# A change to a kernel

A Trainium2 kernel in raw Bass. Each change is traced through the code before it is run; then its result is given, and at the end why.

## The inputs

From the reference program:

~~~python
D_MODEL = 1024
BATCH = 1
SEQ = 1024
DEPTH = 2
CHUNK = 64
HEAD_DIM = 64
N_HEADS_A = 8
N_HEADS_B = 8
D_A = N_HEADS_A * HEAD_DIM
D_B = N_HEADS_B * HEAD_DIM
D_MIX = D_A + D_B
IN_COLS = 2 * D_A + 3 * D_B
GMLP_BLOCK = 128
ATT_LEFT_CHUNKS = 8
ATT_BAND = (ATT_LEFT_CHUNKS + 1) * CHUNK
REL_CLIP = 128
N_REL = 2 * REL_CLIP + 1
CONV_WIDTH = 31
D_CONV = D_MODEL
D_FF = ((-(-8 * D_MODEL // 3)) + 255) // 256 * 256
N_EVEN = (DEPTH + 1) // 2
N_ODD = DEPTH // 2
EPS = 1e-6
NEG_INF = -1e30
kernel_name = "hybrid_gmlp_relattn_conformerconv_encoder"
_drawn_inputs = setup_inputs
def setup_inputs(seed: int = 0) -> dict:
    key = jax.random.key(seed)
    ks = jax.random.split(key, 24)
    f32 = jnp.float32
    nrm = lambda k, shape, scale: jax.random.normal(k, shape, f32) * scale
    return {
        "x": nrm(ks[0], (BATCH, SEQ, D_MODEL), 1.0),
        "w_in": nrm(ks[1], (N_EVEN, D_MODEL, IN_COLS), D_MODEL ** -0.5),
        "w_out": nrm(ks[2], (N_EVEN, D_MIX, D_MODEL), D_MIX ** -0.5),
        "a_ln_g": 1.0 + nrm(ks[3], (N_EVEN, D_A), 0.05),
        "a_ln_b": nrm(ks[4], (N_EVEN, D_A), 0.02),
        "a_ws": nrm(ks[5], (N_EVEN, N_HEADS_A, GMLP_BLOCK, GMLP_BLOCK), GMLP_BLOCK ** -0.5),
        "a_bs": 1.0 + nrm(ks[6], (N_EVEN, N_HEADS_A, GMLP_BLOCK), 0.1),
        "b_rel": nrm(ks[7], (N_EVEN, N_HEADS_B, N_REL), 0.2),
        "c_w1": nrm(ks[8], (N_ODD, D_MODEL, 2 * D_CONV), D_MODEL ** -0.5),
        "c_b1": nrm(ks[9], (N_ODD, 2 * D_CONV), 0.02),
        "c_dw": nrm(ks[10], (N_ODD, CONV_WIDTH, D_CONV), CONV_WIDTH ** -0.5),
        "c_bdw": nrm(ks[11], (N_ODD, D_CONV), 0.02),
        "c_ln_g": 1.0 + nrm(ks[12], (N_ODD, D_CONV), 0.05),
        "c_ln_b": nrm(ks[13], (N_ODD, D_CONV), 0.02),
        "c_w2": nrm(ks[14], (N_ODD, D_CONV, D_MODEL), D_CONV ** -0.5),
        "c_b2": nrm(ks[15], (N_ODD, D_MODEL), 0.02),
        "g_mix": 1.0 + nrm(ks[16], (DEPTH, D_MODEL), 0.05),
        "g_ffn": 1.0 + nrm(ks[17], (DEPTH, D_MODEL), 0.05),
        "f_wg": nrm(ks[18], (DEPTH, D_MODEL, D_FF), D_MODEL ** -0.5),
        "f_wu": nrm(ks[19], (DEPTH, D_MODEL, D_FF), D_MODEL ** -0.5),
        "f_wd": nrm(ks[20], (DEPTH, D_FF, D_MODEL), D_FF ** -0.5),
        "g_final": 1.0 + nrm(ks[21], (D_MODEL,), 0.05),
    }
def setup_inputs(seed=0):
    import zlib
    import numpy as np
    out = dict(_drawn_inputs(seed))
    spreads = {}
    factors = {'a_ln_g': 2.973,
     'a_ln_b': 7.28,
     'b_rel': 4.524,
     'c_b1': 5.29,
     'c_bdw': 3.173,
     'c_ln_b': 6.085,
     'c_b2': 3.855,
     'c_ln_g': 2.754}
    for name, (base, spread) in spreads.items():
        noise = np.random.default_rng([zlib.crc32(name.encode()), seed]).standard_normal(out[name].shape)
        drawn = base * np.exp(spread * noise) if base else spread * noise
        out[name] = __import__('jax').numpy.asarray(drawn.astype(out[name].dtype))
    for name, factor in factors.items():
        out[name] = (out[name] * factor).astype(out[name].dtype)
    return out
~~~

## The kernel

This version passes the check below. Parts that the changes do not touch are left out, as marked.

~~~python
from contextlib import ExitStack
import concourse.bass as bass
from concourse import mybir
F32 = mybir.dt.float32
F32R = mybir.dt.float32r
ALU = mybir.AluOpType
ACT = mybir.ActivationFunctionType
AX = mybir.AxisListType
P = 128
T = 1024
D = 1024
NT = D // P
HALF = 512
HEADS = 8
HD = 64
D_FF = 2816
FT = D_FF // P
GROUPS = (8, 8, 6)
CONV_W = 31
PAD = CONV_W - 1
POOL_TAPS = (0, 8) + (10,) * (NT - 3) + (7,)
PE_TAPS = (0,) * (NT - 2) + (12, 10)
EPS = 1e-6
NEG = -1e30
QUAD = 4
PAIR = 2
BAND = 640
SKEW = 256
EXT = 384
PROBS = 4
UNITS = 16
AHEAD = 4
FILL = (4, 4, 4, 4, 4, 4, 3, 3, 2) + (0,) * 7
HALF_ENDS = (1, 3, 5, 8)
DMA_RING = 1024
SBUF_FREE = DMA_RING + 128
IN_CHUNKS = 20
PRE_CHUNKS = 14
COLS = {}
# ... lines 40 to 44 left out
N_COLS = _at
def build(nc, x, w_in, w_out, w_ws, b_bs, ln_g, ln_b, rel_ext, rel_far, per_channel, w_c1, w_c2, w_gu, w_dn, out):
    ctx = ExitStack()
    with ctx:
        K = 1024
        X0, PH, PL, RAW, WH, WL, RS, CON, ARENA = (SBUF_FREE + n for n in (
            0, 32 * K, 64 * K, 96 * K, 112 * K, 120 * K, 128 * K, 132 * K, 132 * K + 3328))
        QH, QL, TMP = ARENA, ARENA + 32 * K, ARENA + 64 * K
        def at(name, shape, offset, dt=F32):
            return nc.alloc_sbuf_tensor_at(name, shape, dt, offset=offset)
        xt = at("xt", [P, NT, T], X0)
        p_hi = at("p_hi", [P, NT, T], PH, F32R)
        p_lo = at("p_lo", [P, NT, T], PL, F32R)
        q_hi = at("q_hi", [P, NT, T], QH, F32R)
# ... lines 59 to 69 left out
        assert N_COLS * 4 <= 1536
        au = at("au", [P, 8, T], QH)
        vb_tok = at("vb_tok", [P, 8, 512], QH)
        vb = at("vb", [P, 4, T], QL)
# ... lines 74 to 83 left out
        k_next = at("k_next", [P, T], QL + 12 * K)
        yb = at("yb", [P, 3, T], QL)
        probs_t = at("probs_t", [P, BAND], TMP + 20 * K)
        skew_fix = at("skew_fix", [P, 2, SKEW], TMP + 8 * K)
# ... lines 88 to 102 left out
        ps = nc.alloc_psum_tensor("ps", [P, 8, HALF], F32)
        def pair(j):
            return ps[:, 2 * j:2 * j + 2, :].rearrange("p a n -> p (a n)")
        rel_rows = nc.dram_tensor("rel_rows", (P, HEADS * EXT), F32, kind="Internal").ap()
        def sem(name):
            return nc.alloc_semaphore(name)
# ... lines 109 to 119 left out
        ln_stats, ln_var_ready, ln_root, va_step = sem("ln_stats"), sem("ln_var_ready"), sem("ln_root"), sem("va_step")
        gates_done, gates_evacuated, ya_ready = sem("gates_done"), sem("gates_evacuated"), sem("ya_ready")
        mix_hi_ready, mix_ready, mix_last_ready = sem("mix_hi_ready"), sem("mix_ready"), sem("mix_last_ready")
        qk_fixed, v_fixed, skew_fixed, yb_taken = sem("qk_fixed"), sem("v_fixed"), sem("skew_fixed"), sem("yb_taken")
        half_done, half_taken = sem("half_done"), sem("half_taken")
        scores_done, near_biased, near_ready = sem("scores_done"), sem("near_biased"), sem("near_ready")
        shift_ready, exp_done, prob_step, probs_ready = sem("shift_ready"), sem("exp_done"), sem("prob_step"), sem("probs_ready")
        probs_turned, probs_t_ready, pv_done = sem("probs_turned"), sem("probs_t_ready"), sem("pv_done")
        yb_hi_ready, skew_masked, mask_set = sem("yb_hi_ready"), sem("skew_masked"), sem("mask_set")
        silu_done, product_ready, act_hi_ready, act_ready = sem("silu_done"), sem("product_ready"), sem("act_hi_ready"), sem("act_ready")
        sigmoid_done, tap_done, z_cleared = sem("sigmoid_done"), sem("tap_done"), sem("z_cleared")
# ... lines 131 to 137 left out
        def before(n, counts):
            return sum(counts[:n]) if type(n) is int else n * counts[2] + (sum(counts[:2]) - 2 * counts[2])
        def scaled_before(n):
            return before(n, POOL_TAPS)
        def folded_before(n):
            return before(n, [max(taps - 1, 0) for taps in POOL_TAPS])
        VE_TAPS = [CONV_W - a - b for a, b in zip(POOL_TAPS, PE_TAPS)]
        def taps_before(n):
            return before(n, [taps + 1 for taps in VE_TAPS])
        def conv_pairs(body, pe_like):
            body(0)
            with pe_like.Fori(1, NT // 2 - 1) as i:
                body(i)
            body(NT // 2 - 1)
        def keys(t):
            tiles = min(t + 1, 5)
            near = min(tiles, 2) * P
            return tiles, near, tiles * P - near
        def place(m, u):
            t = u // 2
            return (9 - t if type(m) is int and m == 3 and u >= 4 else t), u % 2
        START = 1
        c_out = IN_CHUNKS
# ... lines 161 to 178 left out
        def _(sp):
            def load_pairs(c0, first, pairs, src):
                with sp.Fori(first, pairs) as r:
                    i = sp.snap(r)
                    for j in range(PAIR):
                        sp.wait_ge(w_lo_ready, i * PAIR + (c0 + j - 1))
                        s = src(i, j)
                        sp.dma_start(raw[:, j, 0:s.shape[-1]], s).then_inc(raw_loaded[j], 16)
# ... lines 187 to 200 left out
            sp.dma_start(rel_rows, bass.AP(tensor=rel_ext.tensor, offset=0, ap=[[0, P], [1, HEADS * EXT]])).then_inc(rel_spread, 16)
            load_pairs(0, 2, PRE_CHUNKS // PAIR, lambda i, j: w_in[i * PAIR + j])
            sp.wait_ge(rel_spread, 16)
            sp.wait_ge(gates_done, 4)
            sp.wait_ge(va_step, 24)
            sp.dma_start(skew[:, :, :], bass.AP(tensor=rel_rows.tensor, offset=P - 1, ap=[[HEADS * EXT - 1, P], [EXT, HEADS], [1, SKEW]])
                         ).then_inc(skew_loaded, 16)
            load_pairs(0, PRE_CHUNKS // PAIR, IN_CHUNKS // PAIR, lambda i, j: w_in[i * PAIR + j])
            load_pairs(c_out, 0, NT // PAIR, lambda i, j: w_out[i * PAIR + j])
            for layer in range(2):
# ... lines 211 to 221 left out
        def _(pool):
# ... lines 223 to 230 left out
            def low(c, s):
                pool.wait_ge(w_hi_ready, c + 1)
                pool.tensor_tensor(w_lo[:, s, :], raw[:, s, :], w_hi[:, s, :].bitcast(F32), ALU.subtract).then_inc(w_lo_ready, 1)
            def split_low(first, last):
                with pool.Fori(first, last) as i:
                    for j in range(PAIR):
                        low(i * PAIR + j, j)
            split_low(0, (IN_CHUNKS + 2) // PAIR)
            for n in range(NT - 1):
                pool.wait_ge(mix_hi_ready, n + 1)
                y = au[:, 4 + n, :] if n < 4 else yb[:, n - 4, :]
                pool.tensor_tensor(p_lo[:, n, :], y, p_hi[:, n, :].bitcast(F32), ALU.subtract).then_inc(mix_ready, 1)
            split_low((IN_CHUNKS + 2) // PAIR, (c_conv + 6) // PAIR)
            def conv_sums(i):
                for e in range(2):
                    n = i * 2 + e
                    peeled = type(n) is int
                    taps = POOL_TAPS[n + 1 if peeled and n + 1 < NT else 2]
                    acc = pool_sum[(e + 1) % 2]
                    splits = not peeled or n + 2 < NT - 0 and n < NT - 2
                    for k in range(1, taps if not (peeled and n + 1 >= NT) else 0):
                        if splits and k in (taps // 3, 2 * taps // 3):
                            low(n * 2 + (c_conv + 6 + (0 if k == taps // 3 else 1)), 0 if k == taps // 3 else 1)
                        if k == 1:
# ... lines 255 to 266 left out
            for n in range(1, NT, 2):
                pool.wait_ge(s_hi_ready, n + 1)
                pool.tensor_tensor(p_lo[:, n, :], silus[n % 4][:, :], p_hi[:, n, :].bitcast(F32), ALU.subtract).then_inc(s_odd_ready, 1)
            split_low((c_conv + 18) // PAIR, chunks // PAIR)
        @block.tensor
        def _(pe):
            def product(j, k, m_hi, m_lo, tiles, bank, halves=(0, 1)):
                hi, lo = (w[:, j % 2, k * P:(k + 1) * P] for w in (w_hi, w_lo))
                for n, (w, m) in enumerate(((hi, m_hi), (hi, m_lo), (lo, m_hi))):
                    for half in halves:
                        last = pe.matmul(ps[:, bank(half), :], w, m[:, k, half * HALF:(half + 1) * HALF],
                                         start=(k == 0 and n == 0), stop=(k == tiles - 1 and n == 2))
                return last
            def chunk(c, j, m_hi, m_lo, tiles, ready=None, free=None):
                pe.wait_ge(w_lo_ready, c + 1)
                if type(c) is not int or c >= QUAD:
                    pe.wait_ge(evacuated, c - 3)
                if free is not None:
                    pe.wait_ge(*free)
                for k in range(tiles):
                    if ready is not None:
                        pe.wait_ge(*ready(k))
                    last = product(j, k, m_hi, m_lo, tiles, lambda half: 2 * j + half)
                last.then_inc(gemm_done, 1)
            def quad(c, m_hi, m_lo, tiles, ready=None, free=None, stats=None):
                after = 1 if stats == 0 else 0
                for j in range(QUAD):
                    if j == 3 and stats is not None:
                        pe.wait_ge(root_ready, stats + 1)
                    chunk(c + j, j, m_hi, m_lo, tiles, ready if j == 0 else None, free(j) if free else None)
                    if j == after and stats is not None:
                        norm_stats(stats)
            def quads(c0, n, m_hi, m_lo, tiles, ready, stats=None):
                first = 0
                if stats is not None:
                    quad(c0, m_hi, m_lo, tiles, ready, stats=stats)
                    first = 1
                with pe.Fori(first, n) as i:
                    quad(i * QUAD + c0, m_hi, m_lo, tiles, ready)
            def norm_stats(k):
                pe.wait_ge(sum_added, 9 * (k + 1))
                for half in range(2):
                    last = pe.matmul(ps[:, 6 + half, :], ones[:, :], sumsq[:, half * HALF:(half + 1) * HALF], start=True, stop=True)
                last.then_inc(stats_done, 1)
            def h_of(k):
                return lambda t: (h_ready, NT * k + t + 1)
            def sum_columns(tile):
                for b in range(8):
                    last = pe.matmul(ps[:, 6, b:b + 1], tile[:, b * P:(b + 1) * P], ones[:, 0:1], start=True, stop=True)
                last.then_inc(column_sums, 1)
            def spread(r):
                for b in range(8):
                    pe.wait_ge(column_step, r * 9 + b + 2)
                    last = pe.matmul(ps[:, 4 + b // 4, (b % 4) * P:(b % 4 + 1) * P], ones[:, :], diagonals[:, b, :], start=True, stop=True)
                last.then_inc(rows_ready, 1)
            pe.sem_inc(pv_done, START)
            pe.sem_inc(probs_turned, PROBS)
            pe.wait_ge(consts_set, 1)
            quads(0, 2, p_hi, p_lo, NT, h_of(0), stats=0)
            pe.wait_ge(ident_set, 2)
            pe.wait_ge(gelu_done, 4)
            pe.wait_ge(evacuated, 8)
            for b in range(8):
                for m in range(4):
                    last = pe.transpose(ps[:, b, m * P:(m + 1) * P], au[:, m, b * P:(b + 1) * P], ident[:, :])
                last.then_inc(va_turned, 1)
            quad(8, p_hi, p_lo, NT, free=lambda j: (va_copied, 2 * j + 2))
            pe.wait_ge(va_step, 24)
            pe.wait_ge(ws_masked, 1)
            for m in range(4):
                pe.wait_ge(evacuated, 9 + m)
                for b in range(8):
                    for hh in range(2):
                        h = 2 * m + hh
                        last = pe.matmul(ps[64 * hh:64 * hh + 64, 2 * m + b // 4, (b % 4) * P:(b % 4 + 1) * P],
                                         va_tok[:, b, h * HD:(h + 1) * HD], ws[:, h, :], start=True, stop=True)
                last.then_inc(gates_done, 1)
            for j in range(2):
                chunk(12 + j, j, p_hi, p_lo, NT, free=(gates_evacuated, j + 1))
            for n, b in enumerate((4, 5, 6, 7, 0, 1, 2, 3)):
                if n == 0:
                    pe.wait_ge(gates_evacuated, 4)
                elif n >= 4:
                    pe.wait_ge(evacuated, 13 + b // 2)
                for m in range(4):
                    last = pe.transpose(ps[:, b, m * P:(m + 1) * P], vb[:, m, b * P:(b + 1) * P], ident[:, :])
                last.then_inc(vb_turned, 1)
            pe.wait_ge(mask_set, 2)
            pe.wait_ge(vb_copied, 8)
            def scores(m, u):
                t, hh = place(m, u)
                rows = slice(64 * hh, 64 * hh + 64)
                tiles, near, farther = keys(t)
                k0 = (t + 1 - tiles) * P
                if type(m) is not int or m > 0:
                    if u == 0:
                        pe.wait_ge(qk_fixed, m * 4 + 2)
                    if u == (4 if type(m) is int and m == 3 else 6):
                        pe.wait_ge(qk_fixed, m * 4 + 4)
                if type(m) is not int or m * UNITS + u >= 2:
# ... lines 367 to 375 left out
            def turn(m, u):
                pe.wait_ge(probs_ready, m * UNITS + (u + 1))
                pe.wait_ge(probs_t_ready, START + m * UNITS + u)
                for k in range(keys(place(m, u)[0])[0]):
                    last = pe.transpose(ps[:, 4 + k // 4, (k % 4) * P:(k % 4 + 1) * P], probs[:, u % PROBS, k * P:(k + 1) * P], ident[:, :])
                last.then_inc(probs_turned, 1)
            def values(m, u, final):
                t, hh = place(m, u)
                tiles = keys(t)[0]
                b0 = t + 1 - tiles
                pe.wait_ge(probs_t_ready, START + m * UNITS + (u + 1))
                if u == 0:
                    pe.wait_ge(v_fixed, m * 2 + 1)
                if u == (4 if type(m) is int and m == 3 else 6):
                    pe.wait_ge(v_fixed, m * 2 + 2)
                if hh == 0 and final and u >= 2:
                    pe.wait_ge(mix_last_ready, u // 2)
                elif hh == 0:
                    pe.wait_ge(yb_taken, m * 8 + (u // 2 + 1))
                for k in range(tiles):
                    last = pe.matmul(ps[64 * hh:64 * hh + 64, 6, 0:P], v_fix[:, b0 + k, 64 * hh:64 * hh + 64],
                                     probs_t[:, k * P:(k + 1) * P], start=(k == 0), stop=(k == tiles - 1))
                last.then_inc(pv_done, 1)
            def heads(m, final):
                filled = 0
                for s in range(UNITS):
                    if not final:
                        for _ in range(FILL[s]):
                            n, k = filled // NT, filled % NT
                            j, half = n // 2, n % 2
                            if k == 0:
                                pe.wait_ge(half_taken, START + m * 4 + n)
                                pe.wait_ge(w_lo_ready, m * 2 + (PRE_CHUNKS + j + 1))
                            last = product(j, k, p_hi, p_lo, NT, lambda _: 7, (half,))
                            if k == NT - 1:
                                last.then_inc(half_done, 1)
                            filled += 1
                    values(m, s, final)
                    if s + 1 < UNITS:
                        turn(m, s + 1)
                    elif not final:
                        turn(m + 1, 0)
                    if s + AHEAD < UNITS:
                        scores(m, s + AHEAD)
                    elif not final:
                        scores(m + 1, s + AHEAD - UNITS)
            for u in range(AHEAD):
                scores(0, u)
            turn(0, 0)
            with pe.Fori(0, 3) as m:
                heads(m, False)
            heads(3, True)
            pe.sem_inc(gemm_done, IN_CHUNKS - PRE_CHUNKS)
            quad(c_out, p_hi, p_lo, NT, lambda k: (mix_last_ready, 8) if k == NT - 1 else (mix_ready, k + 1))
            quad(c_out + QUAD, p_hi, p_lo, NT)
            for layer in range(2):
                if layer == 1:
                    def conv_chunk(c, j, ready=None):
                        pe.wait_ge(w_lo_ready, c + 1)
                        pe.wait_ge(evacuated, c - 1)
                        for k in range(NT):
                            if ready is not None:
                                pe.wait_ge(*ready(k))
                            last = product(j, k, q_hi, q_lo, NT, lambda half: 2 * j + half)
                        last.then_inc(gemm_done, 1)
                    def conv_total(n, first=False, last=False):
                        pe.wait_ge(tap_done, START + taps_before(n + 1))
                        for half in range(2):
                            step = pe.matmul(ps[:, half, :], ones[:, :], y[:, n, half * HALF:(half + 1) * HALF], start=first, stop=last)
                        if last:
                            step.then_inc(cln_sums, 1)
# ... lines 447 to 451 left out
                    def conv_step(i):
                        for e in range(2):
                            n = i * 2 + e
                            peeled = type(n) is int
                            if not peeled or n + 2 < NT:
                                conv_chunk(n * 2 + (c_conv + 4), 0)
                            if not peeled or n + 2 < NT:
                                conv_chunk(n * 2 + (c_conv + 5), 1)
                    conv_pairs(conv_step, pe)
                    def conv_taps(n, into):
                        e, taps = n % 2, PE_TAPS[n]
                        pe.wait_ge(evacuated, c_conv + 2 * (NT - 1) + into + 1)
                        pe.wait_ge(z_ready, START + n + 1)
                        pe.wait_ge(diagonals_set, sum(PE_TAPS[:n + 1]))
                        for k in range(taps):
                            for half in range(2):
                                at_z = VE_TAPS[n] + k + half * HALF
                                last = pe.matmul(ps[:, 2 * into + half, :], tap_diagonals[e][:, k, :], z_pad[e][:, at_z:at_z + HALF],
                                                 start=(k == 0), stop=(k == taps - 1))
                        last.then_inc(pe_taps_done, 1)
# ... lines 472 to 479 left out
                    spread(0)
                    quads(c_proj, 2, p_hi, p_lo, NT, lambda k: ((s_even_ready, s_odd_ready)[k % 2], k // 2 + 1))
                done = FT * layer
                for n, (c_up, c_dn, g, f0) in enumerate(ffn_at[layer]):
                    norm = 1 + 2 * layer
                    quads(c_up, 2 * g // QUAD, q_hi, q_lo, NT, h_of(norm), stats=norm if n == 0 else None)
                    base = done + f0
                    quads(c_dn, 2, p_hi, p_lo, g, lambda k: (act_ready, START + base + k + 1))
            pe.wait_ge(sum_added, 9 * 5)
            sum_columns(sumsq[:, :])
            spread(1)
        @block.scalar
        def _(se):
            def apart():
                se.wait_ge(eps_set, 1)
            def split_ahead(c, j, read=None):
                s = j % PAIR
                if type(c) is int and c + 2 >= chunks:
                    return
                q = c + (2 - s)
                se.wait_ge(raw_loaded[s], q * 8 + 16)
                if type(c) is not int or c >= 0:
                    se.wait_ge(*(read or (gemm_done, c + 1)))
                se.activation(w_hi[:, s, :], raw[:, s, :], ACT.Copy).then_inc(w_hi_ready, 1)
            def quads(c0, n, work=None, tail=False):
                def body(i, c):
                    for j in range(QUAD):
                        split_ahead(c + j, j)
                        if work is not None:
                            work(i, j, c + j)
                with se.Fori(0, n - 1 if tail else n) as i:
                    body(i, i * QUAD + c0)
                if tail:
                    body(n - 1, (n - 1) * QUAD + c0)
            def prepare(k, n, gain, hi, split=True, square_too=True):
                if not square_too:
                    se.activation(hi[:, n, :], xt[:, n, :], ACT.Copy, scale=gain).then_inc(h_hi_ready, 1)
                    return
                se.wait_ge(sum_added, n + (9 * k + 1))
                if type(n) is not int:
                    apart()
                if split:
                    se.activation(hi[:, n, :], xt[:, n, :], ACT.Copy, scale=gain).then_inc(h_hi_ready, 1)
                se.activation(square[:, :], xt[:, n, :], ACT.Square).then_inc(squared, 1)
            def root_of_columns(r):
                se.wait_ge(column_sums, r + 1)
                se.activation(small[:, 32:40], ps[:, 6, 0:8], ACT.Sqrt, bias=eps, scale=1.0 / D).then_inc(column_root, 1)
            def root(k):
                se.wait_ge(stats_done, k + 1)
                se.activation(rstd[:, :], pair(3), ACT.Sqrt, bias=eps, scale=1.0 / D).then_inc(root_ready, 1)
            def gain(name, n):
                return chan[:, bass.ds(n + COLS[name], 1)]
            se.sem_inc(exp_done, START)
            se.sem_inc(probs_t_ready, START)
            split_ahead(-2, 0)
            se.wait_ge(chan_loaded, 16)
            for n in range(NT):
                se.wait_ge(x_loaded[n], 16)
                prepare(0, n, gain("g_mix", n), p_hi, square_too=False)
                if n == 3:
                    split_ahead(-1, 1)
            for n in range(NT):
                if n:
                    se.wait_ge(sum_added, n)
                se.activation((square, rstd)[n % 2][:, :], xt[:, n, :], ACT.Square).then_inc(squared, 1)
                if n == 4:
                    split_ahead(0, 0)
            se.wait_ge(sum_added, 9)
            se.wait_ge(eps_set, 1)
            root(0)
            split_ahead(1, 1)
            def gelu(i, j, c):
                se.wait_ge(evacuated, c + 1)
                tile = au[:, i * QUAD + j, :]
                apart()
                se.activation(tile, tile, ACT.Gelu_apprx_tanh).then_inc(gelu_done, 1)
            for j in range(QUAD):
                if j >= 2:
                    split_ahead(j, j)
                gelu(0, j, j)
            for j in range(QUAD):
                split_ahead(QUAD + j, j)
                gelu(1, j, QUAD + j)
            for b in range(8):
                se.wait_ge(va_turned, b + 1)
                se.activation(va_tok[:, b, :], ps[:, b, :], ACT.Copy).then_inc(va_copied, 1)
            se.wait_ge(ln_stats, 16)
            se.activation(small[:, 32:40], small[:, 16:32].rearrange("p (b s) -> p b s", s=2)[:, :, 1], ACT.Sqrt, bias=eps
                          ).then_inc(ln_root, 1)
            quads(8, 1)
            for j in range(2):
                split_ahead(12 + j, j)
            for n, b in enumerate((4, 5, 6, 7, 0, 1, 2, 3)):
                se.wait_ge(vb_turned, n + 1)
                se.activation(vb_tok[:, b, :], ps[:, b, :], ACT.Copy).then_inc(vb_copied, 1)
            def exps(m, u):
                tiles, near, farther = keys(place(m, u)[0])
                s = 40 + 8 * (u % 2)
                se.wait_ge(probs_turned, m * UNITS + (u + 1))
                se.wait_ge(shift_ready, m * UNITS + (u + 1))
                se.activation(probs[:, u % PROBS, 0:tiles * P], pair(u % 2)[:, HALF - farther:HALF + near], ACT.Exp,
                              bias=small[:, s + 2:s + 3], accum_out=small[:, s + 3:s + 4]).then_inc(exp_done, 1)
            def copy_turned(m, u):
                n = keys(place(m, u)[0])[0] * P
                se.wait_ge(probs_turned, m * UNITS + (u + 1 + PROBS))
                se.wait_ge(pv_done, START + m * UNITS + u)
                se.activation(probs_t[:, 0:n], pair(2)[:, 0:n], ACT.Copy).then_inc(probs_t_ready, 1)
            def y_high(t):
                se.wait_ge(pv_done, START + 3 * UNITS + (2 * t + 2))
                t = place(3, 2 * t)[0]
                se.activation(p_hi[:, 7, t * P:(t + 1) * P], ps[:, 6, 0:P], ACT.Copy).then_inc(yb_hi_ready, 1)
            def heads(m, final):
                for s in range(UNITS):
                    if final and s % 2:
                        y_high(s // 2)
                    if s + 1 < UNITS:
                        copy_turned(m, s + 1)
                    elif not final:
                        copy_turned(m + 1, 0)
                    if s + AHEAD < UNITS:
                        exps(m, s + AHEAD)
                    elif not final:
                        exps(m + 1, s + AHEAD - UNITS)
                    if not final and s in (4, 9):
                        j = s // 9
                        split_ahead(m * 2 + (PRE_CHUNKS + j), j, (half_done, m * 4 + (2 * j + 2)))
                    if final and s % 2 and s // 2 < 7:
                        n = s // 2
                        se.wait_ge(ya_ready, 4)
                        se.wait_ge(half_done, 12)
                        se.wait_ge(yb_taken, START + 3 * 8)
                        se.activation(p_hi[:, n, :], au[:, 4 + n, :] if n < 4 else yb[:, n - 4, :], ACT.Copy).then_inc(mix_hi_ready, 1)
            for u in range(AHEAD):
                exps(0, u)
            copy_turned(0, 0)
            with se.Fori(0, 3) as m:
                heads(m, False)
            heads(3, True)
            def down(k, name, hi):
                def work(i, j, c):
                    se.wait_ge(evacuated, c + 1)
                    n = i * QUAD + j
                    prepare(k, n, gain(name, n + (8 if name == "g_mix" or k == 3 else 0)), hi, split=k < 4)
                return work
            quads(c_out, 2, down(1, "g_ffn", q_hi))
            for layer in range(2):
                if layer == 1:
                    root(2)
                    def sigmoid(n):
                        se.wait_ge(evacuated, n * 2 + (c_conv + 2))
                        se.wait_ge(z_ready, START + n)
                        if type(n) is not int:
                            apart()
                        se.activation(act[:, :], up[:, :], ACT.Sigmoid, bias=gain("c_b1", n + 8)).then_inc(sigmoid_done, 1)
                    def scale_taps(n, first, last, taps):
                        for k in range(first, last):
                            slot = scaled[k % 3]
                            if k == 0:
                                se.wait_ge(z_ready, START + n + 1)
                            if k < 3:
                                if type(n) is not int or n > 1:
                                    se.wait_ge(tap_folded, folded_before(n))
                            else:
                                se.wait_ge(tap_folded, folded_before(n) + (max(k - 4, 0) + 1))
                            if type(n) is not int:
                                apart()
                            weight = chan[:, bass.ds(n * CONV_W + (COLS["c_dw"] + CONV_W - taps + k), 1)]
                            at_z = CONV_W - taps + k
                            z = z_pad[scale_taps.parity][:, at_z:at_z + T]
                            if k == 0:
                                se.activation(slot[:, :], z, ACT.Identity, scale=weight, bias=gain("c_bdw", n)).then_inc(tap_scaled, 1)
                            else:
                                se.activation(slot[:, :], z, ACT.Copy, scale=weight).then_inc(tap_scaled, 1)
                    split_ahead(c_conv, 0)
                    for n in range(NT - 2, NT):
                        for k in range(PE_TAPS[n]):
                            tap = COLS["c_dw"] + n * CONV_W + VE_TAPS[n] + k
                            se.activation(tap_diagonals[n % 2][:, k, :], ident[:, :], ACT.Copy, scale=chan[:, tap:tap + 1]
                                          ).then_inc(diagonals_set, 1)
                    split_ahead(c_conv + 1, 1)
                    sigmoid(0)
                    split_ahead(c_conv + 2, 0)
                    split_ahead(c_conv + 3, 1)
                    sigmoid(1)
                    def conv_step(i):
                        for e in range(2):
# ... lines 666 to 668 left out
                            more = not peeled or n + 2 < NT
                            if peeled and n + 1 >= NT:
                                continue
                            taps = POOL_TAPS[n + 1 if peeled else 2]
                            cuts = (0, taps // 3 + 1, 2 * taps // 3 + 1, taps)
                            for part in range(3):
                                scale_taps(n + 1, cuts[part], cuts[part + 1], taps)
                                if more and part < 2:
                                    split_ahead(n * 2 + (c_conv + 4 + part), part)
                            if more:
                                sigmoid(n + 2)
# ... lines 680 to 684 left out
                    for n in range(NT):
# ... lines 686 to 688 left out
                        se.wait_ge(cln_silu, n + 1)
                        se.activation(p_hi[:, n, :], buf[:, :], ACT.Copy).then_inc(s_hi_ready, 1)
                    quads(c_proj, 2, down(3, "g_ffn", q_hi))
                norm = 1 + 2 * layer
                root(norm)
                for n, (c_up, c_dn, g, f0) in enumerate(ffn_at[layer]):
                    base = FT * layer + f0
                    def inner(i, j, c):
                        f = i * 2 + (base + j // 2)
                        if j % 2 == 0:
                            se.wait_ge(evacuated, c + 1)
                            se.wait_ge(product_ready, START + f)
                            se.activation(act[:, :], gate[:, :], ACT.Silu).then_inc(silu_done, 1)
                        else:
                            se.wait_ge(product_ready, START + f + 1)
                            apart()
                            se.activation(p_hi[:, i * 2 + j // 2, :], up[:, :], ACT.Copy).then_inc(act_hi_ready, 1)
                    quads(c_up, 2 * g // QUAD, inner)
                    last = n == len(GROUPS) - 1
                    work = down(2 + 2 * layer, "g_mix", q_hi) if last else None
                    quads(c_dn, 2, work, tail=last and layer == 1)
            root_of_columns(1)
        @block.vector
        def _(ve):
            def evacuate(c, j, dst, factor=None):
                ve.wait_ge(gemm_done, c + 1)
                if factor is None:
                    ve.tensor_tensor(dst, pair(j), rstd[:, :], ALU.mult).then_inc(evacuated, 1)
                else:
                    ve.scalar_tensor_tensor(out=dst, in0=pair(j), scalar=factor, in1=rstd[:, :], op0=ALU.mult, op1=ALU.mult
                                            ).then_inc(evacuated, 1)
            def quads(c0, n, work):
                with ve.Fori(0, n) as i:
                    for j in range(QUAD):
                        work(i, j, i * QUAD + (c0 + j))
            def clear_sum(k):
                if k:
                    ve.wait_ge(stats_done, k)
                ve.memset(sumsq[:, :], 0.0).then_inc(sum_added, 1)
            def low_part(k, n, gain, hi, lo):
                ve.wait_ge(h_hi_ready, n + (NT * k + 1))
                ve.scalar_tensor_tensor(out=lo[:, n, :], in0=xt[:, n, :], scalar=gain, in1=hi[:, n, :].bitcast(F32),
                                        op0=ALU.mult, op1=ALU.subtract).then_inc(h_ready, 1)
            def add_square(k, n):
                ve.wait_ge(squared, n + (NT * k + 1))
                ve.wait_ge(sum_added, n + (9 * k + 1))
                added = rstd if k == 0 and n % 2 else square
                ve.tensor_tensor(sumsq[:, :], sumsq[:, :], added[:, :], ALU.add).then_inc(sum_added, 1)
            def invert(k):
                ve.wait_ge(root_ready, k + 1)
                ve.reciprocal(rstd[:, :], rstd[:, :]).then_inc(rstd_ready, 1)
                ve.wait_ge(rstd_ready, k + 1)
            def invert_columns(r):
                ve.wait_ge(column_root, r + 1)
                ve.reciprocal(small[:, 32:40], small[:, 32:40]).then_inc(column_step, 1)
                ve.wait_ge(column_step, r * 9 + 1)
                for b in range(8):
                    ve.tensor_scalar(diagonals[:, b, :], ident[:, :], small[:, 32 + b:33 + b], None, ALU.mult).then_inc(column_step, 1)
                ve.wait_ge(rows_ready, r + 1)
            def gain(name, n):
                return chan[:, bass.ds(n + COLS[name], 1)]
            for counted in (product_ready, act_ready, tap_done, z_ready):
                ve.sem_inc(counted, START)
            ve.sem_inc(yb_taken, START)
            ve.sem_inc(half_taken, START)
            ve.sem_inc(qk_fixed, 4)
            clear_sum(0)
            ve.wait_ge(chan_loaded, 16)
            for n in range(NT):
                ve.wait_ge(x_loaded[n], 16)
                low_part(0, n, gain("g_mix", n), p_hi, p_lo)
            for n in range(NT):
                add_square(0, n)
            ve.wait_ge(tables_loaded, 16 * 6)
            ve.memset(ws[64:P, :, 0:64], 0.0).then_inc(ws_masked, 1)
            invert(0)
            quads(0, 2, lambda i, j, c: evacuate(c, j, au[:, i * QUAD + j, :]))
            for b in range(8):
                ve.wait_ge(va_copied, b + 1)
# ... lines 768 to 786 left out
            for m in range(4):
# ... lines 788 to 793 left out
                ve.wait_ge(gelu_done, 8)
                ve.tensor_tensor(au[:, 4 + m, :], buf[:, :], au[:, 4 + m, :], ALU.mult).then_inc(ya_ready, 1)
            evacuate(12, 0, q_fix[:, :], float(HD) ** -0.5)
            ve.wait_ge(skew_loaded, 16)
# ... lines 798 to 806 left out
            def maxima(m, u):
                t, hh = place(m, u)
                tiles, near, farther = keys(t)
                s = 40 + 8 * (u % 2)
# ... lines 811 to 821 left out
            def shift(m, u):
                s = 40 + 8 * (u % 2)
                ve.wait_ge(near_ready, m * UNITS + (u + 1))
                if u >= 4:
                    ve.tensor_scalar(small[:, s + 2:s + 3], small[:, s:s + 1], small[:, s + 1:s + 2], -1.0, ALU.max, ALU.mult
                                     ).then_inc(shift_ready, 1)
                else:
                    ve.tensor_scalar(small[:, s + 2:s + 3], small[:, s + 1:s + 2], -1.0, None, ALU.mult).then_inc(shift_ready, 1)
            def invert_sum(m, u):
                s = 40 + 8 * (u % 2)
                ve.wait_ge(exp_done, START + m * UNITS + (u + 1))
                ve.reciprocal(small[:, s + 4:s + 5], small[:, s + 3:s + 4]).then_inc(prob_step, 1)
            def normalise(m, u):
                s = 40 + 8 * (u % 2)
                n = keys(place(m, u)[0])[0] * P
                ve.wait_ge(prob_step, m * UNITS + (u + 1))
                ve.tensor_scalar(probs[:, u % PROBS, 0:n], probs[:, u % PROBS, 0:n], small[:, s + 4:s + 5], None, ALU.mult
                                 ).then_inc(probs_ready, 1)
            def softmax(m, u, more=True):
                at_m, at_u = (m, u) if u < UNITS else (m + 1, u - UNITS)
                before = (m, u - 1) if u - 1 < UNITS else (m + 1, u - 1 - UNITS)
                if more:
                    maxima(at_m, at_u)
                if u >= 1:
                    invert_sum(*before)
                if more:
                    shift(at_m, at_u)
                if u >= 1:
                    normalise(*before)
            def copy_v(m, first, last):
                ve.tensor_copy(v_fix[:, first:last, :], vb_tok[:, first:last, bass.ds(m * P, P)] if type(m) is not int else
                               vb_tok[:, first:last, m * P:(m + 1) * P]).then_inc(v_fixed, 1)
            def heads(m, final):
                for s in range(UNITS):
                    u = s + AHEAD
                    if s % 2:
                        t = place(m, s)[0]
                        cols = slice(t * P, (t + 1) * P)
                        if final:
                            ve.wait_ge(yb_hi_ready, s // 2 + 1)
                            ve.tensor_tensor(p_lo[:, 7, cols], ps[:, 6, 0:P], p_hi[:, 7, cols].bitcast(F32), ALU.subtract
                                             ).then_inc(mix_last_ready, 1)
                        else:
                            ve.wait_ge(pv_done, START + m * UNITS + (s + 1))
                            ve.tensor_scalar(yb[:, m, cols], ps[:, 6, 0:P], 1.0, None, ALU.mult).then_inc(yb_taken, 1)
                    if not final and s in HALF_ENDS:
                        n = HALF_ENDS.index(s)
                        cols = slice(n % 2 * HALF, (n % 2 + 1) * HALF)
                        ve.wait_ge(half_done, m * 4 + (n + 1))
                        if n == 0:
                            ve.wait_ge(qk_fixed, m * 4 + 4)
                        if n < 2:
                            ve.scalar_tensor_tensor(out=q_next[:, cols], in0=ps[:, 7, :], scalar=float(HD) ** -0.5, in1=rstd[:, cols],
                                                    op0=ALU.mult, op1=ALU.mult).then_inc(half_taken, 1)
                        else:
                            ve.tensor_tensor(k_next[:, cols], ps[:, 7, :], rstd[:, cols], ALU.mult).then_inc(half_taken, 1)
                    if u <= UNITS or not final:
                        softmax(m, u, not final or u < UNITS)
                    if final:
                        continue
                    if s == 10:
                        ve.wait_ge(half_taken, START + m * 4 + 4)
                        ve.wait_ge(scores_done, m * UNITS + 14)
                        ve.tensor_copy(q_fix[:, 0:7 * P], q_next[:, 0:7 * P]).then_inc(qk_fixed, 1)
                        ve.tensor_copy(k_fix[:, 0:3 * P], k_next[:, 0:3 * P]).then_inc(qk_fixed, 1)
                    if s == 11:
                        ve.wait_ge(scores_done, m * UNITS + 16)
                        ve.tensor_copy(q_fix[:, 7 * P:T], q_next[:, 7 * P:T]).then_inc(qk_fixed, 1)
                        ve.tensor_copy(k_fix[:, 3 * P:T], k_next[:, 3 * P:T]).then_inc(qk_fixed, 1)
                        ve.wait_ge(near_ready, m * UNITS + 16)
                        ve.tensor_copy(skew_fix[:, :, :], skew[:, bass.ds(m * 2 + 2, 2), :]).then_inc(skew_fixed, 1)
                        ve.wait_ge(skew_fixed, m + 2)
                    if s == 14:
                        ve.wait_ge(pv_done, START + m * UNITS + 14)
                        copy_v(m + 1, 0, 3)
                    if s == 15:
                        ve.wait_ge(pv_done, START + m * UNITS + 16)
                        copy_v(m + 1, 3, 8)
            for u in range(AHEAD):
                softmax(0, u)
                if u == 1:
                    ve.wait_ge(vb_copied, 8)
                    copy_v(0, 0, 3)
                    copy_v(0, 3, 8)
            with ve.Fori(0, 3) as m:
                heads(m, False)
            heads(3, True)
            def down(k, name, bias=None):
                def work(i, j, c):
                    n = i * QUAD + j
                    ve.wait_ge(gemm_done, c + 1)
                    if bias is None:
                        ve.tensor_tensor(xt[:, n, :], pair(j), xt[:, n, :], ALU.add).then_inc(evacuated, 1)
                    else:
                        ve.scalar_tensor_tensor(out=xt[:, n, :], in0=pair(j), scalar=gain(bias, n), in1=xt[:, n, :],
                                                op0=ALU.add, op1=ALU.add).then_inc(evacuated, 1)
                    if k is not None:
                        ve.wait_ge(evacuated, c + 1)
                        if k < 4:
                            low_part(k, n, gain(name, n + (8 if name == "g_mix" or k == 3 else 0)), q_hi, q_lo)
                        add_square(k, n)
                return work
            ve.sem_inc(evacuated, IN_CHUNKS - PRE_CHUNKS)
            clear_sum(1)
            quads(c_out, 2, down(1, "g_ffn"))
            for layer in range(2):
                if layer == 1:
# ... lines 929 to 932 left out
                    def make_z(n, parity):
                        ve.wait_ge(sigmoid_done, n + 1)
                        ve.scalar_tensor_tensor(out=z_pad[parity][:, PAD:PAD + T], in0=gate[:, :], scalar=gain("c_b1", n), in1=act[:, :],
                                                op0=ALU.add, op1=ALU.mult).then_inc(z_ready, 1)
                    def take(n, j, again=True):
                        if j == 0 and (type(n) is not int or n > 0):
                            ve.wait_ge(z_ready, START + n)
                        evacuate(n * 2 + (c_conv + j), j, (gate, up)[j][:, :])
# ... lines 941 to 943 left out
                    def conv_step(i):
                        for e in range(2):
                            n = i * 2 + e
                            peeled = type(n) is int
                            first = peeled and n == 0
                            taps = VE_TAPS[n if peeled else 2]
                            done = START + taps_before(n)
                            ahead = {}
                            if first:
                                ahead = {6: lambda: take(1, 0), 15: lambda: (take(1, 1), make_z(1, 1)),
                                         20: lambda: take(2, 0), 29: lambda: take(2, 1)}
                            elif not peeled or n + 2 < NT:
                                ahead = {4: lambda: take(n + 2, 0), taps - 4: lambda: take(n + 2, 1)}
                            sums, z = (pair(2), pair(3)), z_pad[e]
                            for k in range(taps):
# ... lines 959 to 961 left out
                                if k == 0:
                                    ve.wait_ge(z_ready, START + n + 1)
                                if k == 0 and first:
                                    ve.tensor_scalar(total, taken, weight, gain("c_bdw", n), ALU.mult, ALU.add).then_inc(tap_done, 1)
                                elif k == 0:
                                    ve.wait_ge(tap_folded, folded_before(n + 1))
                                    ve.scalar_tensor_tensor(out=total, in0=taken, scalar=weight, in1=pool_sum[e][:, :], op0=ALU.mult,
                                                            op1=ALU.add).then_inc(tap_done, 1)
                                elif k == 1 and peeled and PE_TAPS[n]:
                                    ve.wait_ge(pe_taps_done, n - (NT - 3))
                                    ve.scalar_tensor_tensor(out=total, in0=taken, scalar=weight, in1=pair(e), op0=ALU.mult,
                                                            op1=ALU.add).then_inc(tap_done, 1)
                                elif k == 1:
                                    ve.tensor_scalar(total, taken, weight, None, ALU.mult).then_inc(tap_done, 1)
                                else:
                                    leaves = k % 2 and k + 2 >= taps
                                    ve.scalar_tensor_tensor(out=y[:, n, :] if leaves else total, in0=taken, scalar=weight, in1=total, op0=ALU.mult,
                                                            op1=ALU.add).then_inc(tap_done, 1)
# ... lines 980 to 1000 left out
                    def conv_low(n):
                        ve.wait_ge(s_hi_ready, n + 1)
                        ve.tensor_tensor(p_lo[:, n, :], silus[n % 4][:, :], p_hi[:, n, :].bitcast(F32), ALU.subtract).then_inc(s_even_ready, 1)
                    for n in range(NT):
                        if n >= 3 and n % 2:
                            conv_low(n - 3)
                        if n >= 4 and n % 2:
                            ve.wait_ge(s_odd_ready, (n - 4) // 2 + 1)
                        elif n >= 4:
                            ve.wait_ge(s_even_ready, (n - 4) // 2 + 1)
                        ve.tensor_tensor(silus[n % 4][:, :], y[:, n, :], pair(2), ALU.mult).then_inc(cln_scaled, 1)
# ... lines 1012 to 1018 left out
                for n, (c_up, c_dn, g, f0) in enumerate(ffn_at[layer]):
                    base = FT * layer + f0
                    def inner(i, j, c):
# ... lines 1022 to 1031 left out
                        k = i * 2 + j // 2
                        ve.tensor_tensor(p_lo[:, k, :], up[:, :], p_hi[:, k, :].bitcast(F32), ALU.subtract).then_inc(act_ready, 1)
                    quads(c_up, 2 * g // QUAD, inner)
                    last = n == len(GROUPS) - 1
# ... lines 1036 to 1040 left out
def kernel(x, w_in, w_out, a_ln_g, a_ln_b, a_ws, a_bs, b_rel, c_w1, c_b1, c_dw, c_bdw, c_ln_g, c_ln_b, c_w2, c_b2,
# ... lines 1042 to 1046 left out
    def by_chunk(w):
        w = np.asarray(w)
        k, n = w.shape
        return w.reshape(k // P, P, n // P, P).transpose(2, 1, 0, 3).reshape(n // P, P, k)
    def by_partition(v):
        v = np.asarray(v)
        return v.reshape(-1, P).T
# ... lines 1054 to 1077 left out
    args = {k: nc.dram_tensor(f"in_{k}", v.shape, mb.dt.from_np(v.dtype), kind="ExternalInput").ap() for k, v in arrays.items()}
    args["out"] = nc.dram_tensor("out", (NT, P, T), mb.dt.float32, kind="ExternalOutput").ap()
# ... lines 1080 to 1083 left out
~~~

## The check

Each version is built for the chip and then run in the instruction-level simulator with its race detector on. The run must end, and the outputs must be finite and agree with the reference within bounds. A version can fail by a data race, a semaphore race, a deadlock, NaN or inf, wrong values, a read of memory that it has not written, or a refusal by the build. The simulator fills memory that was never written with NaN and refuses most reads of bytes that still belong to an earlier tile. The race detector takes semaphore waits and drains, with what follows from them, as order. Queue order serves between TensorE's matmuls and transposes, except in the row-tile case below; on another engine it does not order a compute instruction's write after an earlier compute instruction's read, whatever the distance. It also counts as data races, when nothing orders them, two engines on one PSUM bank and 32-partition quadrant, reads included; two matmuls from different row tiles of one tiling mode into one bank and quadrant; and two Pool instructions in which different Q7 cores both read or both write the same 16 partitions, the cores being counted from each operand's start partition. A wait on an engine's compute instruction covers its earlier compute instructions. Most reads of SBUF or PSUM bytes last written under another tensor's name are refused, padding included.

## Change 1, to the kernel above

~~~diff
--- before.py
+++ after.py
@@ -603,12 +603,6 @@
                     if not final and s in (4, 9):
                         j = s // 9
                         split_ahead(m * 2 + (PRE_CHUNKS + j), j, (half_done, m * 4 + (2 * j + 2)))
-                    if final and s % 2 and s // 2 < 7:
-                        n = s // 2
-                        se.wait_ge(ya_ready, 4)
-                        se.wait_ge(half_done, 12)
-                        se.wait_ge(yb_taken, START + 3 * 8)
-                        se.activation(p_hi[:, n, :], au[:, 4 + n, :] if n < 4 else yb[:, n - 4, :], ACT.Copy).then_inc(mix_hi_ready, 1)
             for u in range(AHEAD):
                 exps(0, u)
             copy_turned(0, 0)
@@ -877,6 +871,12 @@
                             ve.tensor_tensor(k_next[:, cols], ps[:, 7, :], rstd[:, cols], ALU.mult).then_inc(half_taken, 1)
                     if u <= UNITS or not final:
                         softmax(m, u, not final or u < UNITS)
+                    if final and s % 2 and s // 2 < 7:
+                        n = s // 2
+                        ve.wait_ge(half_done, 12)
+                        ve.wait_ge(ya_ready, 4)
+                        ve.wait_ge(yb_taken, START + 3 * 8)
+                        ve.tensor_copy(p_hi[:, n, :], au[:, 4 + n, :] if n < 4 else yb[:, n - 4, :]).then_inc(mix_hi_ready, 1)
                     if final:
                         continue
                     if s == 10:
~~~

### Trace

1. Hunks in order.
 - Scalar `heads`, final pass, s = 1,3..13: the ACT copy into `p_hi[:, 0..6, :]` goes, with its waits `ya_ready` 4, `half_done` 12, `yb_taken` START+24 and its `mix_hi_ready` increment.
 - Vector `heads`, final pass, the same s, after `softmax` and before `if final: continue`: `ve.tensor_copy` from `au[:, 4+n]` or `yb[:, n-4]` into `p_hi[:, n]`, the same three waits, the same increment. No bank, shape or index changes.

2. Trips. s=1 gives n=0 (`au[:, 4]`), s=7 gives n=3 (`au[:, 7]`), s=9 gives n=4 (`yb[:, 0]`), s=13 gives n=6 (`yb[:, 2]`). `s // 2 < 7` stops s=15. Seven increments come from one engine in order. The printed waiter is Pool's `pool.wait_ge(mix_hi_ready, n + 1)` for n=0..6, `range(NT - 1)`. The counts agree.

3. Are the source bytes complete when Vector reads them? `au[:, 4+m]` is written by Vector with `.then_inc(ya_ready, 1)`, four times; the new wait is for 4. `yb[:, m, cols]` is written by Vector for m=0..2, eight times each, with `yb_taken`; START 1 + 24 = 25, the waited value. The Trainium skill's VectorE page says the DRAIN does not make a same-engine read-after-write safe, so a covering wait or an explicit drain is needed, and these waits give one. Both reads use the names under which the bytes were written.

4. Can the write to `p_hi[:, n]` meet a TensorE read? The fill products in heads 0..2 read `p_hi` and post `half_done` at `k == NT - 1`. FILL sums to 24+3+3+2 = 32, which is 4 halves of 8 tiles. Three trips make 12, and `ve.wait_ge(half_done, 12)` covers every one. Earlier gemms precede those matmuls on TensorE. Vector's own old reads in `low_part(0, ...)` posted `h_ready`, which TensorE waited on through `h_of(0)` before its products, so they too lie behind `half_done`. The initial ACT writes come before `h_ready` through `h_hi_ready`. Nothing remains unordered here.

5. Does Vector block in a circle? At s=1 it first waits `yb_hi_ready` 1. Scalar's `y_high(0)` needs `pv_done` 1+48+2 = 51, from TensorE `values(3, 1)`. That unit needs `probs_t_ready` and no `mix_hi_ready`. The three new waits concern increments issued before heads(3): `half_done` 12 was already awaited by Vector at m=2, s=8. A middle trip, s=7, awaits `yb_hi_ready` 4 and then copies; `values(3, 8)` waits `mix_last_ready` 4, posted before that copy. Pool's lows for chunks 0..21 precede its mix loop, and their w_hi parts come from Scalar in heads up to m=2. No cycle forms.

6. What did Scalar lose with its waits? `y_high(0)` writes `p_hi[:, 7]` and always preceded them at s=1. Its `pv_done` 51 comes after all heads(2) products on TensorE. Its read of bank 6 follows `values(3, 0)`, which waited `yb_taken` 3*8+1 = 25, so Vector's last heads(2) read of bank 6 has ended. Later, `mix_last_ready` separates Vector's read from the next TensorE write, and `yb_hi_ready` separates Scalar's read from Vector's. `exps` and `copy_turned` carry their own waits.

7. `q_hi` overlays `au`, and `q_lo` overlays `yb`. Could Scalar's `down(1)` write `q_hi` while Vector or Pool still reads `au`? Scalar waits `evacuated` 21; Vector evacuates chunk 20 after `gemm_done` 21. The TensorE offset is 6 on 14 completed chunks, so 21 requires chunk 20 itself, which waits `mix_ready` up to 7 and `mix_last_ready` 8. Pool's `mix_ready` 7 follows its read and `mix_hi_ready` 7, hence all seven Vector copies. The same chain covers Vector's later `q_lo` writes over `yb`.

8. Is Pool's subtraction still right? It reads `p_hi[:, n]` after the copy's increment and forms y minus p_hi. TensorE waits `mix_ready` per k. Operands are SBUF to SBUF, 128 partitions, 4-byte, legal on VectorE. The output is F32R as before; the Trainium skill does not say how a VectorE copy rounds to it. Vector already writes `p_lo`, an F32R tensor, so the output type is not new there. A possible 2-port mode only blocks Pool for a time, and source and destination do not overlap.

9. Neighbours on Vector: at s=13, u=17 skips `softmax`, so the copy follows the `p_lo[:, 7]` write, a disjoint tile. After s=15 comes `clear_sum(1)`, on another buffer; its address is left out, but its place is unchanged relative to readers and Vector's copies do not touch `sumsq` by name. `maxima` is partly left out and was not altered.

10. Weighing: no fault was met. The riskiest new access is Vector's write of `p_hi[:, n]` against TensorE's fill reads, closed by `ve.wait_ge(half_done, 12)`. A residual doubt is the F32R rounding of the copy. The forecast is that the version should pass.

Verdict before the run: it passes the check (chance of passing: 91 in 100).

### Result

The version passed the check.

## Why change 1 passed

A near version failed with a data race:

~~~text
RaceCondition: Single-core race (core 0)
WRITE(p_hi_50) without proper synchronization with prior op WRITE(p_hi_50) which is DVE instruction #452, but this WRITE is only synchronized with DVE instructions through #450.
Prior Instruction I-9583 : DVE TensorCopy wait:S[yb_taken]>=25 out=[dt.float32r@p_hi_50_set:[[8192, 128], [1, 1024]]] in=[dt.float32@au_62_set+4096:[[8192, 128], [1, 1024]]]  update:S[mix_hi_ready]++1
Current Instruction I-7398 : ACT Activation wait:S[yb_taken]>=25 out=[dt.float32r@p_hi_50_set:[[8192, 128], [1, 1024]]] in=[dt.float32@au_62_set+4096:[[8192, 128], [1, 1024]], 0, 1, 0] func=ActivationFunctionType.Copy  update:S[mix_hi_ready]++1
~~~

From that version to this one:

~~~diff
--- before.py
+++ after.py
@@ -604,29 +604,4 @@
                         j = s // 9
                         split_ahead(m * 2 + (PRE_CHUNKS + j), j, (half_done, m * 4 + (2 * j + 2)))
-            def y_high(t):
-                se.wait_ge(pv_done, START + 3 * UNITS + (2 * t + 2))
-                t = place(3, 2 * t)[0]
-                se.activation(p_hi[:, 7, t * P:(t + 1) * P], ps[:, 6, 0:P], ACT.Copy).then_inc(yb_hi_ready, 1)
-            def heads(m, final):
-                for s in range(UNITS):
-                    if final and s % 2:
-                        y_high(s // 2)
-                    if s + 1 < UNITS:
-                        copy_turned(m, s + 1)
-                    elif not final:
-                        copy_turned(m + 1, 0)
-                    if s + AHEAD < UNITS:
-                        exps(m, s + AHEAD)
-                    elif not final:
-                        exps(m + 1, s + AHEAD - UNITS)
-                    if not final and s in (4, 9):
-                        j = s // 9
-                        split_ahead(m * 2 + (PRE_CHUNKS + j), j, (half_done, m * 4 + (2 * j + 2)))
-                    if final and s % 2 and s // 2 < 7:
-                        n = s // 2
-                        se.wait_ge(ya_ready, 4)
-                        se.wait_ge(half_done, 12)
-                        se.wait_ge(yb_taken, START + 3 * 8)
-                        se.activation(p_hi[:, n, :], au[:, 4 + n, :] if n < 4 else yb[:, n - 4, :], ACT.Copy).then_inc(mix_hi_ready, 1)
             for u in range(AHEAD):
                 exps(0, u)
~~~

The change moves the seven final-pass copies into `p_hi[:, 0..6, :]` from ScalarE to VectorE, so it holds only if no tile is written by both engines without an order between the writes. Change 1 deletes the ScalarE block ending in `se.activation(p_hi[:, n, :], ...)`.

The near version had a second `def heads` in the ScalarE part. It replaced the first definition and still held that block, while VectorE already ran `ve.tensor_copy`. The message names both writers at offset 0 of `p_hi`, reading `au` at element 4096, which is `au[:, 4, :]`: n = 0, s = 1. Both wait `yb_taken` at 25 and both post `mix_hi_ready`. ACT was ordered behind DVE only through #450, and the DVE copy is #452. The rule, from the message and the check, is that two writes to the same bytes on different engines need an order between them. Deleting the duplicate removes the second writer and the second set of increments.

The remaining VectorE write is ordered after TensorE's fill reads by `ve.wait_ge(half_done, 12)`, after the sources by `ya_ready` 4 and `yb_taken` 25, and before Pool's subtraction by `mix_hi_ready`. What removing the `half_done` wait would do is not run.

On a chip. No chip run of this version is shown, and a pass in the simulator leaves that open.

The trace in hindsight. The forecast was right. Steps 1 and 2 hold the deciding fact: the ScalarE copy is gone, and seven VectorE increments meet Pool's seven waits. Step 4 closes the overwrite against TensorE: FILL sums to 32, four halves of eight tiles, so three trips give `half_done` 12. Step 7 closes the later reuse of `au` and `yb` through `evacuated` 21. The trace never says outright that ScalarE and VectorE must not both write the tile with no order between the writes, though its hunk list shows the ScalarE copy gone. Step 8 left the F32R output of the copy open; the pass settles that the build accepts it and the values stay in bounds, in the simulator only. Step 9 touches left-out `maxima` and the unprinted address of `sumsq`; the outcome does not rest on them.

To carry over. When a write moves to another engine, check that every copy of the old write and its increment is gone, including in a later redefinition of the same function. Then check that the new writer carries the waits for its sources and for earlier readers of the destination.
